# A change to a kernel

A Trainium2 kernel in raw Bass. Each change is traced through the code before it is run; then its result is given, and at the end why.

## The inputs

From the reference program:

~~~python
D_MODEL = 2048
BATCH = 1
SEQ = 256
DEPTH = 2
MIX_WIDTH = D_MODEL
N_MIXERS = 4
GROUP_WIDTH = MIX_WIDTH // N_MIXERS
FN_HEADS = 4
FN_HEAD_DIM = GROUP_WIDTH // FN_HEADS
S5_GROUP_CH = 16
S5_GROUPS = GROUP_WIDTH // S5_GROUP_CH
S5_STATE = 64
HEAD_DIM = 128
ATT_HEADS = GROUP_WIDTH // HEAD_DIM
KV_HEADS = ATT_HEADS // 2
Q_BLOCK = 128
GRID_W = 64
ROPE_THETA = 10000.0
AXIS_ROT_DIM = HEAD_DIM // 2
RW_HEAD_DIM = 64
RW_HEADS = GROUP_WIDTH // RW_HEAD_DIM
RW_DECAY_LORA = 32
RW_AICL_LORA = 32
RW_GATE_LORA = 96
RW_GN_EPS = 64e-5
PEER_HEADS = 8
PEER_KEY_DIM = 128
PEER_HALF = PEER_KEY_DIM // 2
PEER_N_KEYS = 128
PEER_EXPERTS = PEER_N_KEYS * PEER_N_KEYS
PEER_TOPK = 16
PEER_CHUNK = 128
NORM_EPS = 1e-6
COL_SIZES = (GROUP_WIDTH, GROUP_WIDTH, ATT_HEADS * HEAD_DIM, KV_HEADS * HEAD_DIM,
             KV_HEADS * HEAD_DIM, GROUP_WIDTH, GROUP_WIDTH, GROUP_WIDTH, GROUP_WIDTH)
PROJ_WIDTH = sum(COL_SIZES)
kernel_name = 'hymba_style_hybrid_encoder_peer'
~~~

The reference program's inputs, by name, type and shape:

~~~text
x: float32 [1, 256, 2048]
norm_mix: float32 [2, 2048]
w_in: float32 [2, 2048, 4096]
fourier_w: float32 [2, 512, 512]
s5_lam_re: float32 [2, 2, 32, 64]
s5_lam_im: float32 [2, 2, 32, 64]
s5_log_step: float32 [2, 2, 32]
s5_b_re: float32 [2, 2, 32, 64, 16]
s5_b_im: float32 [2, 2, 32, 64, 16]
s5_c_re: float32 [2, 2, 32, 16, 64]
s5_c_im: float32 [2, 2, 32, 16, 64]
s5_d: float32 [2, 32, 16]
s5_w_glu: float32 [2, 512, 512]
attn_q_norm: float32 [2, 128]
attn_k_norm: float32 [2, 128]
rwkv_mu: float32 [2, 4, 2, 512]
rwkv_w0: float32 [2, 2, 512]
rwkv_w1: float32 [2, 2, 512, 32]
rwkv_w2: float32 [2, 2, 32, 512]
rwkv_a0: float32 [2, 2, 512]
rwkv_a1: float32 [2, 2, 512, 32]
rwkv_a2: float32 [2, 2, 32, 512]
rwkv_g1: float32 [2, 512, 96]
rwkv_g2: float32 [2, 96, 512]
rwkv_k_k: float32 [2, 512]
rwkv_k_a: float32 [2, 512]
rwkv_r_k: float32 [2, 8, 64]
rwkv_ln_w: float32 [2, 512]
rwkv_ln_b: float32 [2, 512]
branch_norm: float32 [2, 2048]
w_out: float32 [2, 2048, 2048]
norm_ffn: float32 [2, 2048]
peer_w_query: float32 [2, 2048, 1024]
peer_sub_keys: float32 [2, 8, 2, 128, 64]
peer_u: float32 [2, 16384, 2048]
peer_v: float32 [2, 16384, 2048]
~~~

## The kernel

This version passes the check below. Parts that the changes do not touch are left out, as marked.

~~~python
import math
from contextlib import ExitStack
import numpy as np
import concourse.bass as bass
from concourse import mybir
P = 128
F32 = mybir.dt.float32
U32 = mybir.dt.uint32
ALU = mybir.AluOpType
ACT = mybir.ActivationFunctionType
AX = mybir.AxisListType
DEPTH, SEQ, D = 2, 256, 2048
TB = SEQ // P
KT = D // P
GW = 512
GT = GW // P
# ... lines 17 to 19 left out
HEAD = 128
# ... lines 21 to 23 left out
NCH = SEQ // CH
CPB = P // CH
RH = 64
PEER_H, KEYS, TOPK = 8, 128, 16
EXPERTS = KEYS * KEYS
WRING = 3
TILES = KEYS
# ... lines 31 to 33 left out
DENSE = SEQ - SET * SETS
# ... lines 35 to 46 left out
ROWS = {}
# ... lines 48 to 50 left out
NROWS = sum(n for _, n in ROWS.values())
assert NROWS <= P
MIX_TABLES = ("rot", "cos", "sin", "dft_ch", "dft_seq")
def constants(mixing):
# ... lines 55 to 57 left out
    half = HEAD // 2
# ... lines 59 to 84 left out
    where, at = {}, 0
# ... lines 86 to 88 left out
    return np.concatenate([np.asarray(v, np.float64) for v in parts.values()], 1).astype(np.float32), where
class Steps:
    def __init__(self, engine, own):
        self.engine, self.own, self.count = engine, own, {}
    def __call__(self, instruction, sem=None, wait=True):
        sem = self.own if sem is None else sem
        instruction.then_inc(sem, 1)
        self.count[sem.name] = self.count.get(sem.name, 0) + 1
        if wait:
            self.engine.wait_ge(sem, self.count[sem.name])
def build(nc, t, out):
    _, where = constants(False)
    whole = ExitStack()
    with whole:
        first_sem = []
        def sem(name):
            s = whole.enter_context(nc.semaphore(name))
            first_sem.append(s)
            return s
        def sb(stack, name, shape, dt=F32):
            return stack.enter_context(nc.sbuf_tensor(name, shape, dt))
        def ps(stack, name, shape, dt=F32):
            return stack.enter_context(nc.psum_tensor(name, shape, dt))
        x = sb(whole, "x", [P, TB, D])
        consts = sb(whole, "consts", [P, where["eps_gn"][1]])
        cols = sb(whole, "cols", [P, NROWS + 96])
        pcol = cols[:, 0:NROWS]
        mus = sb(whole, "mus", [P, 16])
        layer_base = sb(whole, "layer_base", [P, 1])
        def c(name, a=None, b=None):
            lo, hi = where[name]
            return consts[:, lo if a is None else lo + a:hi if b is None else lo + b]
# ... lines 121 to 145 stand in the diff
            first = first_group(nc, low)
            mixers(nc, t, layer, sem, sb, ps, c, col, x, pcol, mus, mixT, rwT, ycT, cols, cols_in, first)
            mix.close()
            arena = nc.alloc_sbuf_tensor_at("arena", [P, 9 * 1024], F32, offset=low + 40 * 1024)
            bank = ps(rw, "bank", [P, 8, 512])
            out_w = {"place": arena[:, 0:8192].rearrange("p (i k n) -> p i k n", i=PLACES, k=GT),
                     "in": [sem(f"out_w_in{i}") for i in range(PLACES)], "used": sem("out_w_used")}
            rwkv(nc, t, layer, sem, bank, c, col, x, mus, rwT, ycT, arena, out_w, low, first)
            KB = 1024
            W = nc.alloc_sbuf_tensor_at("ex_W", [P, TILES, DENSE], F32, offset=low)
            sb(rw, "under_W", [P, (low + 80 * KB - nc.sbuf_base) // 4])
            at = lambda name, shape, kb: nc.alloc_sbuf_tensor_at(name, shape, F32, offset=low + kb * KB)
            query = {"w": at("query_w", [P, WRING, KT, P], 16), "skT": at("skT", [P, PEER_H, KEYS], 4),
                     "sk": at("rt_sk", [P, PEER_H, 2, KEYS // 2], 0), "squares": at("rt_squares", [P, GW], 8),
# ... lines 160 to 166 stand in the diff
                def _(sp):
# ... lines 168 to 179 stand in the diff
PARTS = 4
PARTS_BEFORE = 12
PARTS_BATCH = 5
TURN_BANKS = (5, 4, 3, 2, 1, 0)
EL = 16
# ... lines 185 to 198 left out
    V, kq, sk = nc.vector, first["kq"], first["sk"]
# ... lines 200 to 204 left out
    V, kd = nc.vector, first["kd"]
# ... lines 206 to 208 left out
def prepare_keys(nc, do, col, first, i):
    V, kk, kb = nc.vector, first["kk"], first["kb"]
# ... lines 211 to 214 left out
def prepare_decays(nc, do, first, i):
    V, dec, D1, Pc, Pe, pend = nc.vector, decay(first, i), first["D1"], first["Pc"], first["Pe"], first["pend"]
# ... lines 217 to 226 left out
    do(V.reciprocal(first["IP"][:], Pc[:]), wait=False)
# ... lines 228 to 231 left out
def prepare_pairs(nc, do, first, i):
    V, AR, kk = nc.vector, first["AR"][:, i % 2], first["kk"]
    s2 = lambda a: a.rearrange("p (b s) -> p b s", b=TB)
    for d in range(2):
        do(V.scalar_tensor_tensor(AR[:, d, :, 0, :], s2(first["Pe"][:, d, :]), -1.0, s2(kk[:]), ALU.mult, ALU.mult),
           wait=False)
        do(V.tensor_tensor(AR[:, d, :, 1, :], s2(first["Pc"][:, d, :]), s2(first["sr"][:]), ALU.mult), wait=False)
    do(V.tensor_tensor(first["KH"][:], first["kd"][:], first["IP"][:], ALU.mult), wait=False)
    do(V.tensor_tensor(first["BH"][:], first["kb"][:], first["IP"][:], ALU.mult), wait=False)
# ... lines 241 to 248 stand in the diff
                                                                             "turn_out")]
# ... lines 250 to 258 left out
    with ExitStack() as st:
        _, table_at = constants(True)
        tables = sb(st, "mix_tables", [P, 2048])
        def mt(name, a=None, b=None):
            lo, hi = table_at[name]
            return tables[:, lo if a is None else lo + a:hi if b is None else lo + b]
        h = sb(st, "pj_h", [P, D])
        wglu = h[:].rearrange("p (k n) -> p k n", k=GT)
        hT = sb(st, "pj_hT", [P, KT, SEQ])
        piece = sb(st, "pj_piece", [P, 2, KT, PW])
        work = sb(st, "s5_work", [P, 6, 1024])
        BT = sb(st, "s5_BT", [P, 2, 8, P])
        CT = sb(st, "s5_CT", [P, 2, 8, P])
        table = sb(st, "s5_table", [P, 2, 2, 1024])
# ... lines 273 to 279 stand in the diff
        bu, yb, pj_bank = bank[:, 0:4, :], bank[:, 4, :], bank[:, 6:8, :]
        bexp = [work[:, i].rearrange("p (q n) -> p q n", q=32) for i in range(2)]
        cexp = [work[:, 2 + i].rearrange("p (q n) -> p q n", q=8) for i in range(2)]
# ... lines 283 to 300 left out
        low, lowg = first["low"], first["lowg"][0:96]
# ... lines 302 to 304 left out
        with nc.Block() as block:
            @block.sync
            def _(sp):
                for n, u in enumerate(PIECES):
                    if n == 2:
                        for i, name in enumerate(("s5_b_re", "s5_b_im")):
                            sp.dma_start(raw[:, i].rearrange("p (q h) -> p q h", q=32),
                                         t[name][layer].rearrange("d (g e) p h -> (e p) (d g) h", e=2)).then_inc(raw_in, 16)
# ... lines 313 to 322 stand in the diff
                        sp.dma_start(tables[:, 0:table_at["dft_seq"][1]], t["mix_tables"]).then_inc(tables_in, 16)
                    if n == left + 1:
                        sp.wait_ge(bu_mm, 16)
                        sp.dma_start(wf, t["fourier_w"][layer].rearrange("(k p) n -> p k n", p=P)).then_inc(w_four_in, 16)
                        sp.wait_ge(table_ready, 8)
                        for d in range(2):
                            sp.dma_start(w1[:, :, 32 * d:32 * d + 32],
                                         t["rwkv_w1"][layer, d].rearrange("(k p) n -> p k n", p=P)).then_inc(w_low_in, 16)
                            sp.dma_start(w1[:, :, 64 + 32 * d:96 + 32 * d],
                                         t["rwkv_a1"][layer, d].rearrange("(k p) n -> p k n", p=P)).then_inc(w_low_in, 16)
                        sp.dma_start(g1, t["rwkv_g1"][layer].rearrange("(k p) n -> p k n", p=P)).then_inc(w_low_in, 16)
                        for d in range(2):
                            sp.dma_start(w2[32 * d:32 * d + 32, :], t["rwkv_w2"][layer, d]).then_inc(up_in, 16)
                            sp.dma_start(w2[64 + 32 * d:96 + 32 * d, :], t["rwkv_a2"][layer, d]).then_inc(up_in, 16)
                        sp.dma_start(g2, t["rwkv_g2"][layer]).then_inc(up_in, 16)
# ... lines 338 to 358 stand in the diff
                        if r == PARTS - 1:
                            mm.then_inc(piece_mm, 1)
# ... lines 361 to 373 left out
                pe.wait_ge(piece_out, 1)
                pe.wait_ge(turn_out, 8)
                def drive(i, half):
                    ct, d = order[i]
                    if i:
                        pe.wait_ge(x_ready, 2 * i - 1 + half)
                    if ct == 2 and d == 0 and half == 0:
                        pe.wait_ge(piece_out, 2)
                    for j in (2 * half, 2 * half + 1):
                        for part in range(2):
                            mm = mmul(bu[:, j, part * SEQ:part * SEQ + SEQ], BT[32 * j:32 * j + 32, part, d * 4 + ct, :],
                                      mixT[32 * j:32 * j + 32, T_B + ct, :], start=(part == 0), stop=True,
                                      skip_group_check=True)
# ... lines 387 to 476 left out
                def up(ip):
                    for u in (2, 3, 0, 1):
                        o, r = begin(), slice(32 * u, 32 * u + 32)
                        for e in range(2):
                            i = 2 * ip + e
                            mm = mmul(o[:, e * SEQ:e * SEQ + SEQ], w2[r, i * P:i * P + P], low[r, :], start=(e == 0), stop=True,
                                      skip_group_check=True)
# ... lines 484 to 490 left out
                for h_ in range(4):
                    o = begin()
                    for k in range(TB):
                        for b in range(TB):
                            at = k * 256 + b * P
# ... lines 496 to 529 left out
                for a, n in ((0, 2), (2, 1)):
                    o = begin()
                    for g in range(n):
                        for k in range(GT):
                            mm = mmul(o[:, g * SEQ:g * SEQ + SEQ], c("ones"), four(sq[a + g])[:, k, :],
                                      start=(g == 0 and k == 0), stop=(k == GT - 1), skip_group_check=True)
                    end(mm)
                parts(PARTS * left + 2 * PARTS + 1, 3)
            @block.scalar
# ... lines 539 to 548 stand in the diff
                        u = PIECES[n]
                        dst = mixT[:, 2 * u:2 * u + 2] if u < 8 else rwT[:, 2 * u - 16:2 * u - 14]
                        do(A.copy(dst, pj_bank[:, n % 2, :].rearrange("p (m s) -> p m s", m=2)), piece_out)
# ... lines 552 to 589 left out
                for h_ in range(4):
                    for b in range(TB):
                        i = 2 * h_ + b
                        do(A.activation(Pr[:, h_, b, :], S[:, h_, b, :], ACT.Exp, scale=SCALE,
                                        bias=st8[:, 1, i:i + 1], accum_out=st8[:, 2, i:i + 1]), exps_ready, wait=False)
# ... lines 595 to 602 left out
                def gates(ip):
                    for u in (2, 3, 0, 1):
# ... lines 605 to 607 left out
                        for e in range(2):
                            i, src, last = 2 * ip + e, o[:, e * SEQ:e * SEQ + SEQ], unit_out if e else None
                            if u >= 2:
                                do(A.activation(rate(first, i)[:, d], src.rearrange("p (n k) -> p n k", n=4), ACT.Sigmoid,
                                                bias=col("a0", 4 * d + i)), last)
# ... lines 613 to 638 left out
            def _(pool):
                do = Steps(pool, pool_own)
                G = nc.gpsimd
                pool.wait_ge(factor_ready, 2)
                for i, (ct, d) in enumerate(order):
                    q0 = d * 16 + ct * 4
                    lo = lambda k: factor[:, 0, k, q0:q0 + 4].unsqueeze(2).to_broadcast([P, 4, EL, EL])
                    hi = lambda k: factor[:, 1, k, q0:q0 + 4].unsqueeze(3).to_broadcast([P, 4, EL, EL])
                    q4 = lambda a: a.rearrange("p (j m n) -> p j m n", j=4, m=EL)
                    if i == 1:
                        pool.wait_ge(c_ready, 1)
                    if i >= 2:
                        pool.wait_ge(x_ready, 2 * (i - 1))
                    Tc, Ts = q4(table[:, i % 2, 0]), q4(table[:, i % 2, 1])
                    do(G.tensor_tensor(Tc, lo(0), hi(0), ALU.mult), wait=False)
                    do(G.tensor_tensor(q4(tmp[:]), lo(1), hi(1), ALU.mult))
                    do(G.tensor_tensor(Tc, Tc, q4(tmp[:]), ALU.subtract))
                    do(G.tensor_tensor(Ts, lo(1), hi(0), ALU.mult), wait=False)
                    do(G.tensor_tensor(q4(tmp[:]), lo(0), hi(1), ALU.mult))
                    do(G.tensor_tensor(Ts, Ts, q4(tmp[:]), ALU.add), table_ready)
            @block.vector
# ... lines 660 to 681 stand in the diff
                    do(V.memset(factor[:, f, 1, :, 0:1], 0.0), cols_ready, wait=False)
                mu = col("mu", 0, 32).rearrange("p (i s g) -> p i s g", i=4, s=2)
                m4 = mus[:].rearrange("p (i g) -> p i g", i=4)
                do(V.tensor_tensor(m4, mu[:, :, 0, :], mu[:, :, 1, :], ALU.add))
                do(V.tensor_scalar(mus[:], mus[:], -1.0, 1.0, ALU.mult, ALU.add), wait=False)
# ... lines 687 to 851 left out
    V, src = nc.vector, rwT[:, 4 * kind + i, :]
# ... lines 853 to 877 left out
        mm = nc.tensor.matmul(bank[:, out_bank(n) + b, :], ycT[:, br * GT + k, b * P:b * P + P],
                              out_w["place"][:, i % PLACES, k, :], start=(br == (2 if n else 0) and k == 0),
                              stop=(br == 3 and k == GT - 1), skip_group_check=True)
    if last == TB * GT:
        mm.then_inc(out_w["used"], 1)
def rwkv(nc, t, layer, sem, bank, c, col, x, mus, rwT, ycT, arena, out_w, base, first):
# ... lines 884 to 888 left out
    def at(events, i, name):
        return i * len(events) + events.index(name) + 1
    kq_ready, kq_mm, root_out, prepared = [sem("rw_" + n) for n in ("kq", "kq_mm", "kk_root", "prepared")]
    pe_ev, act_ev, dve_ev = sem("rw_pe"), sem("rw_act"), sem("rw_dve")
    state_mm, out_mm, state_ready, y_ready = sem("rw_state_mm"), sem("rw_out_mm"), sem("rw_state"), sem("rw_y_ready")
    branch_own, branches_ready = sem("rw_branch_own"), sem("rw_branches")
    stat_mm, root_ready, sqd_ready = sem("rw_stat_mm"), sem("rw_root"), sem("rw_sqd")
    dve_own, act_own, sq_d_ready = sem("rw_dve_own"), sem("rw_act_own"), sem("rw_sq_d")
# ... lines 897 to 907 left out
    diag = spare[:].rearrange("p a s -> p (a s)").rearrange("p (d n k) -> p d n k", d=2, n=NCH)
    sr, sk, sv, kk, kq, kd, kb, Pc, IP = [first[n] for n in ("sr", "sk", "sv", "kk", "kq", "kd", "kb", "Pc", "IP")]
# ... lines 910 to 927 left out
    with nc.Block() as block:
        @block.sync
        def _(sp):
            for m in range(CHUNKS):
                u, br = divmod(m, 2)
                if m >= 4:
                    sp.wait_ge(chunk_used, m - 3)
                sp.dma_start(chunk[m % 4], t["w_out"][layer][br * GW:(br + 1) * GW, unit_cols(u)]
                             .rearrange("(k p) n -> p k n", p=P)).then_inc(chunk_in[m % 4], 16)
            sp.wait_ge(pe_ev, at(PE_EV, GT - 1, "gh1"))
            for i in range(EARLY + PLACES):
                out_piece(nc, t, layer, out_w, sp, i)
# ... lines 940 to 1134 left out
        def _(pool):
            do = Steps(pool, branch_own)
            G = nc.gpsimd
            for g in range(3):
                four = ycT[:, 4 * g:4 * g + 4, :]
                do(G.tensor_tensor(four, four, rstd[:, g, :].unsqueeze(1).to_broadcast([P, 4, SEQ]), ALU.mult))
                do(G.tensor_tensor(four, four, col("branch", 4 * g, 4).unsqueeze(2).to_broadcast([P, 4, SEQ]), ALU.mult),
                   branches_ready)
        @block.scalar
        def _(act):
            do = Steps(act, act_own)
            A = nc.scalar
# ... lines 1147 to 1238 left out
                        do(V.tensor_tensor(mats["W"][:, d], mats["NT"][:, d],
                                           c("ident").unsqueeze(1).to_broadcast([P, 4, P]), ALU.add), wait=False)
# ... lines 1241 to 1255 left out
                        do(V.tensor_tensor(jk(mats["W"], d), bank[:, (0 if name == "w4" else 4) + d, :],
                                           jk(mats["W"], d), ALU.add), dve_ev, wait=False)
# ... lines 1258 to 1330 left out
        mm = nc.tensor.matmul(bank[:, h % 2, 0:SEQ], query["w"][:, h % WRING, k, :], hT[k // 4][:, k % 4, :], start=(k == 0),
                              stop=(k == KT - 1), skip_group_check=True)
    return mm
def route(nc, t, layer, sem, sb, bank, c, col, x, ycT, hT, query, out_w):
    small_in, x_added, turn_mm = sem("rt_small_in"), sem("rt_x"), sem("rt_turn_mm")
    sums_ready, sum_ready, rms_ready = sem("rt_sums"), sem("rt_sum"), sem("rt_rms")
    hT_ready, sk_mm, sk_out = sem("rt_hT"), sem("rt_sk_mm"), sem("rt_sk_out")
    dve_own, act_own = sem("rt_dve"), sem("rt_act")
    with ExitStack() as st:
        sk, skT, rms, squares = query["sk"], query["skT"], query["rms"], query["squares"]
        ssq = sb(st, "rt_ssq", [P, 2, 4])
        with nc.Block() as block:
            @block.sync
            def _(sp):
                sp.dma_start(sk[:], t["peer_sub_keys"][layer].rearrange("h e k d -> k h e d")).then_inc(small_in, 16)
                for i in range(EARLY + PLACES, len(OUT_PIECES)):
                    out_piece(nc, t, layer, out_w, sp, i)
                for h in range(WRING):
                    query_piece(nc, t, layer, query, sp, h)
            @block.tensor
            def _(pe):
                tr = nc.tensor.transpose
                def turn(g):
                    pe.wait_ge(x_added, 2 * g + 2)
                    a = 6 if g == 3 else out_bank(g)
                    for b in range(TB):
                        for k in range(4):
                            mm = tr(bank[:, a + b, k * P:k * P + P], x[:, b, (4 * g + k) * P:(4 * g + k + 1) * P], c("ident"))
                    mm.then_inc(turn_mm, 1)
                for i in range(EARLY, len(OUT_PIECES)):
                    if i == len(OUT_PIECES) - 2:
                        pe.wait_ge(small_in, 16)
                        pe.wait_ge(x_added, 2)
                        for h in range(PEER_H):
                            mm = tr(bank[:, 6 + h // 4, h % 4 * P:h % 4 * P + P], sk[:, h].rearrange("p e d -> p (e d)"),
                                    c("ident"))
                        mm.then_inc(sk_mm, 1)
                    if i == len(OUT_PIECES) - 1:
                        pe.wait_ge(sk_out, 2)
                        turn(0)
                        turn(1)
                    out_products(nc, out_w, bank, pe, ycT, i, 0, TB * GT)
                turn(2)
                pe.wait_ge(query["w_in"][0], 16)
                pe.wait_ge(hT_ready, 2)
                query_products(nc, query, bank, hT, 0, 0, 8)
                turn(3)
                pe.wait_ge(hT_ready, 3)
                query_products(nc, query, bank, hT, 0, 8, 12)
            @block.scalar
            def _(act):
                do = Steps(act, act_own)
                A = nc.scalar
                for g in range(4):
                    if g == 2:
                        act.wait_ge(sk_mm, 1)
                        for i in range(2):
                            do(A.copy(skT[:, 4 * i:4 * i + 4].rearrange("p h k -> p (h k)"), bank[:, 6 + i, :]), sk_out)
                    for b in range(TB):
                        act.wait_ge(x_added, 2 * g + b + 1)
                        do(A.activation(squares[:], x[:, b, g * GW:(g + 1) * GW], ACT.Square,
                                        accum_out=ssq[:, b, g:g + 1]), sums_ready)
                act.wait_ge(sum_ready, 1)
                do(A.activation(rms[:, 1], rms[:, 0], ACT.Sqrt, scale=1.0 / D, bias=c("eps")), rms_ready)
            @block.vector
            def _(dve):
                do = Steps(dve, dve_own)
                V = nc.vector
                def turned(g):
                    dve.wait_ge(turn_mm, g + 1)
                    a = 6 if g == 3 else out_bank(g)
                    do(V.tensor_tensor(hT[g].rearrange("p k (b s) -> p b k s", b=TB),
                                       bank[:, a:a + 2, :].rearrange("p b (k s) -> p b k s", k=4),
                                       col("norm_ffn", 4 * g, 4).unsqueeze(1).unsqueeze(3).to_broadcast([P, TB, 4, P]),
                                       ALU.mult), hT_ready)
                for g in range(4):
                    if g == 3:
                        turned(0)
                        turned(1)
                    dve.wait_ge(out_w["used"], block_done(g))
                    for b in range(TB):
                        xs = x[:, b, g * GW:(g + 1) * GW]
                        do(V.tensor_tensor(xs, bank[:, out_bank(g) + b, :], xs, ALU.add), x_added)
                turned(2)
                turned(3)
                dve.wait_ge(sums_ready, 8)
                do(V.tensor_reduce(rms[:, 0], ssq[:], AX.X, ALU.add), sum_ready)
                dve.wait_ge(rms_ready, 1)
                do(V.reciprocal(rms[:, 2], rms[:, 1]))
# ... lines 1420 to 1424 left out
    return sum(16 if i >= rows_ahead(0) else 32 for i in range(n % RING, n + 1, RING))
# ... lines 1426 to 1432 stand in the diff
    best_ready, exp_ready, picks_ready, picks_mm, picks_out = [sem("ex_" + n) for n in ("best", "exp", "picks", "picks_mm",
# ... lines 1434 to 1437 left out
                                                                                          "gelu", "sums")]
# ... lines 1439 to 1444 stand in the diff
        score = at("score", [P, TB * PEER_H, 2, KEYS], 40)
        ring = sb(st, "ex_tile", [P, SLOTS, KT * P])
        place = sb(st, "ex_row", [P, RING, D])
        h_wide = sb(st, "ex_h_wide", [P, D])
        four = sb(st, "ex_four", [P, 4, P])
        scratch = nc.sbuf_base
# ... lines 1451 to 1479 left out
        with nc.Block() as block:
            @block.sync
            def _(sp):
                def u_tile(i, slot, free):
                    if free is not None:
                        sp.wait_ge(tile_mm, free)
                    sp.dma_start(ring[:, slot, :], t["peer_uT"][layer, i].rearrange("p k e -> p (k e)"))\
                        .then_inc(tile_in[slot], 16)
                for h in range(WRING, PEER_H):
                    sp.wait_ge(q_mm, h - WRING + 1)
                    query_piece(nc, t, layer, query, sp, h)
                sp.dma_start(cols[:], t["cols"][layer + 1]).then_inc(cols_in, 16)
                whole_laps = TILES // SLOTS
                for i in range(SLOTS):
                    u_tile(i, i, None)
                with sp.Fori(1, whole_laps) as lap:
                    for e in range(SLOTS):
# ... lines 1497 to 1502 stand in the diff
                    s, table, step = n // (2 * STEPS), n // STEPS % 2, n % STEPS
                    if n >= RING:
                        pool.wait_ge(place_free, n - RING + 1)
                    if n >= rows_ahead(0):
                        nc.gpsimd.indirect_dma_start(
                            out=place[:, n % RING, :], out_offset=None, in_=whole_rows[table][:, :],
                            in_offset=bass.IndirectOffsetOnAxis(ap=rows[:, s, 2, step:step + 1], axis=0))\
                            .then_inc(row_in[n % RING], 16)
                        return
                    for half in range(2):
                        nc.gpsimd.indirect_dma_start(
# ... lines 1514 to 1516 left out
                            .then_inc(row_in[n % RING], 16)
                def v_tile(j):
# ... lines 1519 to 1522 left out
                    nc.gpsimd.indirect_dma_start(
                        out=ring[:, slot, :], out_offset=None, in_=whole_rows[1][:, :],
                        in_offset=bass.IndirectOffsetOnAxis(ap=wanted[:, j:j + 1], axis=0),
                        bounds_check=DEPTH * EXPERTS - 1, oob_is_err=False).then_inc(v_in[slot], 16)
# ... lines 1527 to 1534 left out
            def _(pe):
                mmul, tr = nc.tensor.matmul, nc.tensor.transpose
# ... lines 1537 to 1620 left out
                for j in range(TILES):
                    i = TILES + j
                    pe.wait_ge(v_in[i % SLOTS], layer * (16 * ((TILES - 1 - j % SLOTS) // SLOTS + 1)) + 16 * (j // SLOTS + 1))
# ... lines 1624 to 1629 left out
                    for m in range(KT):
# ... lines 1631 to 1633 left out
                        mm = mmul(bank[:, at_, lo:lo + DENSE], ring[:, i % SLOTS, m * P:m * P + P], W[:, j, :],
                                  start=(j == 0 and m % 3 == 0), stop=(j == TILES - 1), skip_group_check=True)
                        if j == TILES - 1 and (m % 3 == 2 or m == KT - 1):
                            mm.then_inc(out_mm, 1)
                    if j < TILES - 1:
# ... lines 1639 to 1654 stand in the diff
                def scores_out(h):
                    act.wait_ge(score_mm, h + 1)
                    for b in range(TB):
                        A.activation(score[:, b * PEER_H + h], bank[:, 2:4, b * P:b * P + P], ACT.Copy,
                                     scale=query["rms"][:, 2, b:b + 1]).then_inc(score_out, 1)
# ... lines 1660 to 1665 left out
                def tile(j):
# ... lines 1667 to 1669 left out
                    if n:
                        if j >= FIRST + 2:
                            act.wait_ge(tile_times, j - FIRST - 1)
                        last = A.activation(act_w[:, j % 2, 0:n], a[:, 0:n], ACT.Gelu)
                    if n < DENSE:
                        last = A.activation(W[:, j, n:DENSE], a[:, n:DENSE], ACT.Gelu)
                    last.then_inc(tile_out, 1)
# ... lines 1677 to 1694 left out
                for j in range(TILES):
# ... lines 1696 to 1705 left out
                    if 0 <= g < GROUPS:
                        act.wait_ge(gates_mm, g + 1)
                        src = bank[:, G_BANKS[g % len(G_BANKS)], :].rearrange("p (c e) -> p e c", c=GROUP)
                        A.copy(W[:, j:TILES, GROUP * g:GROUP * g + GROUP], src[:, j:TILES, :]).then_inc(gates_put, 1)
# ... lines 1710 to 1722 left out
                for i in range(6):
                    act.wait_ge(out_mm, i + 1)
# ... lines 1725 to 1730 stand in the diff
                V = nc.vector
                def top16(values, out_v, out_i):
                    rest = left[:, 0:values.shape[-1]]
# ... lines 1734 to 1829 left out
                    do(V.tensor_copy(wide[:, b, :], query["rms"][:, 2, b:b + 1].to_broadcast([P, P])),
                       rms_wide if b else None, wait=False)
# ... lines 1832 to 1858 left out
                for j in range(FIRST, TILES):
# ... lines 1860 to 1870 left out
                    V.tensor_tensor(W[:, j, 0:n], W[:, j, 0:n], act_w[:, j % 2, 0:n], ALU.mult).then_inc(tile_times, 1)
# ... lines 1872 to 1879 left out
                for n in range(served(TILES - 1), ROWS_IN):
# ... lines 1881 to 1883 left out
                        fold_add(1, (n - FOLD_1_AT) // 2)
# ... lines 1885 to 1899 stand in the diff
        "branch_norm", "w_out", "norm_ffn", "peer_w_query", "peer_sub_keys", "peer_u", "peer_v"]
_SMALL = ["norm_mix", "norm_ffn", "rwkv_mu", "rwkv_w0", "rwkv_a0", "rwkv_k_k", "rwkv_k_a", "rwkv_r_k", "rwkv_ln_w",
          "rwkv_ln_b", "branch_norm", "s5_d", "attn_q_norm", "attn_k_norm", "s5_lam_re", "s5_lam_im", "s5_log_step"]
def columns(inputs):
    small = [np.asarray(inputs[n], np.float32) for n in _SMALL]
# ... lines 1905 to 1911 left out
def kernel(**inputs):
# ... lines 1913 to 1915 left out
    arrays = {f"in_{n}": np.ascontiguousarray(inputs[n]) for n in _INS if n not in _SMALL}
# ... lines 1917 to 1922 stand in the diff
    build(nc, t, out)
    r = run_bass_kernel_spmd(nc, [arrays], core_ids=[0])
    return r.results[0]["out_x"]
~~~

## The check

Each version is built for the chip and then run in the instruction-level simulator with its race detector on. The run must end, and the outputs must be finite and agree with the reference within bounds. A version can fail by a data race, a semaphore race, a deadlock, NaN or inf, wrong values, a read of memory that it has not written, or a refusal by the build. The simulator fills memory that was never written with NaN and refuses most reads of bytes that still belong to an earlier tile.

## Change 1, to the kernel above

~~~diff
--- before.py
+++ after.py
@@ -121,25 +121,16 @@
         def col(name, i=0, n=1):
             at = ROWS[name][0] + i
             return pcol[:, at:at + n]
-        loaded, base_set, stored, cols_in = sem("loaded"), sem("base_set"), sem("stored"), sem("cols_in")
-        with nc.Block() as block:
-            @block.sync
-            def _(sp):
-                sp.dma_start(consts[:], t["consts"]).then_inc(loaded, 16)
-                sp.dma_start(cols[:], t["cols"][0]).then_inc(cols_in, 16)
-                sp.dma_start(x[:], t["x"][0].rearrange("(b p) d -> p b d", p=P)).then_inc(loaded, 16)
-                sp.wait_ge(loaded, 32)
-            @block.vector
-            def _(dve):
-                dve.memset(layer_base[:], 0.0).then_inc(base_set, 1)
-                dve.wait_ge(base_set, 1)
+        cols_in = sem("cols_in")
+        low = -(-nc.sbuf_base // 32) * 32 + 16 * SEQ * 4
+        open_layer(nc, t, sem, ps, c, col, x, consts, cols, layer_base, cols_in, low)
         row_in = [sem(f"row_in{i}") for i in range(RING)]
         v_in = [sem(f"v_in{i}") for i in range(SLOTS)]
         kept = len(first_sem)
         with nc.Fori(0, DEPTH) as layer:
             rw = ExitStack()
             ycT = sb(rw, "ycT", [P, 16, SEQ])
-            low = nc.sbuf_base
+            assert low == nc.sbuf_base
             rwT = sb(rw, "rwT", [P, 16, SEQ])
             mix = ExitStack()
             mixT = sb(mix, "mixT", [P, 16, SEQ])
@@ -160,7 +151,7 @@
                      "rms": sb(rw, "rms", [P, 3, TB]), "w_in": [sem(f"query_in{i}") for i in range(WRING)]}
             hT = [ycT[:, 4 * g:4 * g + 4] for g in range(4)]
             route(nc, t, layer, sem, sb, bank, c, col, x, ycT, hT, query, out_w)
-            experts(nc, t, layer, sem, sb, bank, c, x, hT, query, W, low, layer_base, row_in, v_in, cols, cols_in)
+            experts(nc, t, layer, sem, sb, bank, c, col, x, hT, query, W, low, layer_base, row_in, v_in, cols, cols_in, out)
             rw.close()
             with nc.Block() as block:
                 @block.sync
@@ -168,12 +159,93 @@
                     numbers = [s.num for s in first_sem[kept:]]
                     assert numbers == list(range(numbers[0], numbers[0] + len(numbers)))
                     sp.sem_clear(range(numbers[0], numbers[-1] + 1))
+def next_layer(nc, low):
+    at = lambda name, shape, kb: nc.alloc_sbuf_tensor_at("nx_" + name, [P] + shape, F32, offset=low + kb * 1024)
+    return {"diag": at("diag", [TB, P], 40), "ssq": at("ssq", [TB, 4], 42), "rms": at("rms", [TB, 2], 43),
+            "squares": at("squares", [TB, 2, 1024], 16), "hT": at("hT", [KT, SEQ], 48), "piece": at("piece", [2, KT, PW], 64)}
+NX_BANKS = ((6, 7, 2, 3), (4, 5, 0, 1))
+NX_ON_ACT = (1, 2)
+def load_first_pieces(nc, t, layer, nx, engine, pieces_in):
+    for n in range(2):
+        engine.dma_start(nx["piece"][:, n], t["w_first"][layer, n]).then_inc(pieces_in, 16)
+def square_half(nc, nx, x, b, half):
+    return nc.scalar.activation(nx["squares"][:, b, half, :], x[:, b, half * 1024:half * 1024 + 1024], ACT.Square,
+                                accum_out=nx["ssq"][:, b, half:half + 1])
+def sum_halves(nc, nx, b):
+    return nc.vector.tensor_tensor(nx["ssq"][:, b, 2:3], nx["ssq"][:, b, 0:1], nx["ssq"][:, b, 1:2], ALU.add)
+def root(nc, nx, c, b):
+    return nc.scalar.activation(nx["rms"][:, b, 0:1], nx["ssq"][:, b, 2:3], ACT.Sqrt, scale=1.0 / D, bias=c("eps"))
+def diagonal(nc, nx, do, c, b, ready):
+    do(nc.vector.reciprocal(nx["rms"][:, b, 1:2], nx["rms"][:, b, 0:1]))
+    do(nc.vector.tensor_scalar(nx["diag"][:, b, :], c("ident"), nx["rms"][:, b, 1:2], None, ALU.mult), ready, wait=False)
+def turn_normed(nc, nx, bank, x, b, done):
+    for g in range(4):
+        for k in range(4):
+            mm = nc.tensor.matmul(bank[:, NX_BANKS[b][g], k * P:k * P + P], x[:, b, (4 * g + k) * P:(4 * g + k + 1) * P],
+                                  nx["diag"][:, b, :], start=(k == 0), stop=True, skip_group_check=True)
+        mm.then_inc(done, 1)
+def gain_on_dve(nc, nx, bank, col, b, g):
+    return nc.vector.tensor_tensor(nx["hT"][:, 4 * g:4 * g + 4, b * P:b * P + P],
+                                   bank[:, NX_BANKS[b][g], :].rearrange("p (k s) -> p k s", k=4),
+                                   col("norm_mix", 4 * g, 4).unsqueeze(2).to_broadcast([P, 4, P]), ALU.mult)
+def gain_on_act(nc, nx, bank, col, b, g):
+    for k in range(4):
+        last = nc.scalar.activation(nx["hT"][:, 4 * g + k, b * P:b * P + P], bank[:, NX_BANKS[b][g], k * P:k * P + P],
+                                    ACT.Copy, scale=col("norm_mix", 4 * g + k))
+    return last
+def open_layer(nc, t, sem, ps, c, col, x, consts, cols, layer_base, cols_in, low):
+    x_in = [sem(f"op_x_in{b}") for b in range(TB)]
+    consts_in, pieces_in, base_set = sem("op_consts_in"), sem("op_pieces_in"), sem("op_base")
+    squared, summed, rooted, diag_ready = [sem("op_" + n) for n in ("squared", "summed", "rooted", "diag")]
+    turned, dve_own = sem("op_turned"), sem("op_dve")
+    nx = next_layer(nc, low)
+    with ExitStack() as st:
+        bank = ps(st, "op_bank", [P, 8, 512])
         with nc.Block() as block:
             @block.sync
             def _(sp):
-                sp.dma_start(out[0].rearrange("(b p) d -> p b d", p=P), x[:]).then_inc(stored, 16)
-                sp.wait_ge(cols_in, 16 * (DEPTH + 1))
-                sp.wait_ge(stored, 16)
+                for b in range(TB):
+                    sp.dma_start(x[:, b, :], t["x"][0, b * P:b * P + P, :]).then_inc(x_in[b], 16)
+                    if b == 0:
+                        sp.dma_start(consts[:], t["consts"]).then_inc(consts_in, 16)
+                sp.dma_start(cols[:], t["cols"][0]).then_inc(cols_in, 16)
+                load_first_pieces(nc, t, 0, nx, sp, pieces_in)
+                sp.wait_ge(pieces_in, 32)
+            @block.tensor
+            def _(pe):
+                for b in range(TB):
+                    pe.wait_ge(diag_ready, b + 1)
+                    turn_normed(nc, nx, bank, x, b, turned)
+            @block.scalar
+            def _(act):
+                act.wait_ge(consts_in, 16)
+                nc.scalar.activation(nx["ssq"][:, 0, 3:4], c("eps"), ACT.Sqrt)
+                for b in range(TB):
+                    act.wait_ge(x_in[b], 16)
+                    for half in range(2):
+                        square_half(nc, nx, x, b, half).then_inc(squared, 1)
+                    act.wait_ge(summed, b + 1)
+                    root(nc, nx, c, b).then_inc(rooted, 1)
+                act.wait_ge(cols_in, 16)
+                for g in NX_ON_ACT:
+                    act.wait_ge(turned, 4 + g + 1)
+                    gain_on_act(nc, nx, bank, col, 1, g)
+            @block.vector
+            def _(dve):
+                do = Steps(dve, dve_own)
+                dve.memset(layer_base[:], 0.0).then_inc(base_set, 1)
+                for b in range(TB):
+                    dve.wait_ge(squared, 2 * b + 2)
+                    do(sum_halves(nc, nx, b), summed)
+                    dve.wait_ge(rooted, b + 1)
+                    diagonal(nc, nx, do, c, b, diag_ready)
+                dve.wait_ge(cols_in, 16)
+                for b in range(TB):
+                    for g in range(4):
+                        if b == 0 or g not in NX_ON_ACT:
+                            dve.wait_ge(turned, 4 * b + g + 1)
+                            do(gain_on_dve(nc, nx, bank, col, b, g), wait=False)
+                dve.wait_ge(base_set, 1)
 PW = 256
 PIECES = [T_B // 2, T_B // 2 + 1] + list(range(T_B // 2)) + list(range(T_B // 2 + 2, T_R // 2)) \
     + [T_RZ // 2, T_RZ // 2 + 1] + list(range(T_R // 2, T_RZ // 2))
@@ -241,8 +313,7 @@
 def mixers(nc, t, layer, sem, sb, ps, c, col, x, pcol, mus, mixT, rwT, ycT, cols, cols_in, first):
     piece_in = [sem(f"pj_piece_in{i}") for i in range(2)]
     cols_ready, tables_in = sem("pj_cols_ready"), sem("mix_tables_in")
-    h_ready, hT_mm, hT_ready = sem("pj_h_ready"), sem("pj_hT_mm"), sem("pj_hT_ready")
-    rms_ready, piece_mm, piece_out = sem("pj_rms"), sem("pj_mm"), sem("pj_out")
+    piece_mm, piece_out = sem("pj_mm"), sem("pj_out")
     s5_act, s5_arg, pool_own = sem("pj_s5_act"), sem("pj_s5_arg"), sem("pj_pool")
     dve_own, act_own = sem("pj_dve"), sem("pj_act")
     raw_in, wglu_in, exp_ready, turn_mm, turn_out = [sem("s5_" + n) for n in ("raw_in", "wglu_in", "exp", "turn_mm",
@@ -273,7 +344,6 @@
         tmp = sb(st, "s5_tmp", [P, 1024])
         factor = sb(st, "s5_factor", [P, 2, 2, 32, EL])
         v = sb(st, "s5_v", [P, 24, 32])
-        ssq = sb(st, "pj_ssq", [P, 8])
         raw = table[:, 1].rearrange("p a (b n) -> p (a b) n", b=2)
         y = ycT[:, 4:8, :]
         bank = ps(st, "pj_bank", [P, 8, 512])
@@ -313,10 +383,10 @@
                         for i, name in enumerate(("s5_c_re", "s5_c_im")):
                             sp.dma_start(raw[:, 2 + i].rearrange("p (q n) -> p q n", q=8),
                                          t[name][layer].rearrange("d (q g) h p -> (g h) (d q) p", q=GT)).then_inc(raw_in, 16)
-                        sp.wait_ge(hT_mm, 8)
                         sp.dma_start(wglu, t["s5_w_glu"][layer].rearrange("(k p) n -> p k n", p=P)).then_inc(wglu_in, 16)
-                    if n >= 2:
-                        sp.wait_ge(piece_mm, n - 1)
+                    if n < 2:
+                        continue
+                    sp.wait_ge(piece_mm, n - 1)
                     sp.dma_start(piece[:, n % 2], t["w_in"][layer][:, u * PW:(u + 1) * PW]
                                  .rearrange("(k p) n -> p k n", p=P)).then_inc(piece_in[n % 2], 16)
                     if n == 6:
@@ -338,21 +408,13 @@
             @block.tensor
             def _(pe):
                 mmul, tr = nc.tensor.matmul, nc.tensor.transpose
-                for b in range(TB):
-                    pe.wait_ge(h_ready, b + 1)
-                    for k in range(KT):
-                        mm = tr(bank[:, 4 * b + k // 4, k % 4 * P:k % 4 * P + P], h[:, k * P:k * P + P], c("ident"))
-                        if k % 4 == 3:
-                            mm.then_inc(hT_mm, 1)
-                pe.wait_ge(hT_ready, 8)
                 def parts(first, count):
                     for part in range(first, min(first + count, PARTS * len(PIECES))):
                         n, r = divmod(part, PARTS)
                         m, kh = divmod(r, 2)
-                        if r == 0:
-                            pe.wait_ge(piece_in[n % 2], 16 * (n // 2 + 1))
-                            if n >= 2:
-                                pe.wait_ge(piece_out, n - 1)
+                        if r == 0 and n >= 2:
+                            pe.wait_ge(piece_in[n % 2], 16 * (n // 2))
+                            pe.wait_ge(piece_out, n - 1)
                         for k in range(8 * kh, 8 * kh + 8):
                             mm = mmul(pj_bank[:, n % 2, m * SEQ:m * SEQ + SEQ], piece[:, n % 2, k, m * P:m * P + P],
                                       hT[:, k, :], start=(m == 0 and k == 0), stop=(k == KT - 1), skip_group_check=True)
@@ -539,10 +601,6 @@
             def _(act):
                 do = Steps(act, act_own)
                 A = nc.scalar
-                for b in range(TB):
-                    do(A.activation(work[:, 0:2, :].rearrange("p a n -> p (a n)"), x[:, b, :], ACT.Square,
-                                    accum_out=ssq[:, b:b + 1]))
-                    do(A.activation(ssq[:, 2 + b:3 + b], ssq[:, b:b + 1], ACT.Sqrt, scale=1.0 / D, bias=c("eps")), rms_ready)
                 def pieces(first, last):
                     for n in range(first, last):
                         act.wait_ge(piece_mm, n + 1)
@@ -660,22 +718,7 @@
             def _(dve):
                 do = Steps(dve, dve_own)
                 V = nc.vector
-                for b in range(TB):
-                    dve.wait_ge(rms_ready, b + 1)
-                    do(V.reciprocal(ssq[:, 4 + b:5 + b], ssq[:, 2 + b:3 + b]))
-                    if b:
-                        dve.wait_ge(hT_mm, 4)
-                    do(V.tensor_scalar(h[:], x[:, b, :], ssq[:, 4 + b:5 + b], None, ALU.mult), h_ready)
-                    if b == 0:
-                        dve.wait_ge(cols_in, layer * 16 + 16)
-                        do(V.tensor_copy(v[:, 0:3], cols[:, NROWS:NROWS + 96].rearrange("p (a b) -> p a b", a=3)), cols_ready)
-                for b in range(TB):
-                    for q in range(4):
-                        dve.wait_ge(hT_mm, 4 * b + q + 1)
-                        do(V.tensor_tensor(hT[:, 4 * q:4 * q + 4, b * P:b * P + P],
-                                           bank[:, 4 * b + q, :].rearrange("p (k s) -> p k s", k=4),
-                                           col("norm_mix", 4 * q, 4).unsqueeze(2).to_broadcast([P, 4, P]), ALU.mult),
-                           hT_ready, wait=False)
+                do(V.tensor_copy(v[:, 0:3], cols[:, NROWS:NROWS + 96].rearrange("p (a b) -> p a b", a=3)), cols_ready)
                 do(V.tensor_copy(v[:, 23], v[:, 2]), s5_arg)
                 for f in range(2):
                     do(V.memset(factor[:, f, 0, :, 0:1], 1.0), wait=False)
@@ -1426,7 +1469,7 @@
 def served(j):
     gated = min(max(j - FIRST + 1, 0), GROUPS)
     return BEFORE + gated + max(j - FIRST - GROUPS + 1, 0) * 3 // 4
-def experts(nc, t, layer, sem, sb, bank, c, x, hT, query, W, low, layer_base, row_in, v_in, cols, cols_in):
+def experts(nc, t, layer, sem, sb, bank, c, col, x, hT, query, W, low, layer_base, row_in, v_in, cols, cols_in, out):
     q_mm, q_out, score_mm, score_out = [sem("ex_" + n) for n in ("q_mm", "q_out", "score_mm", "score_out")]
     rms_wide, rms_mm, h_scaled = sem("ex_rms_wide"), sem("ex_rms_mm"), sem("ex_h_scaled")
     tile_in, tile_mm, tile_out = [sem(f"ex_tile_in{i}") for i in range(SLOTS)], sem("ex_tile_mm"), sem("ex_tile_out")
@@ -1439,6 +1482,9 @@
     index_ready = sem("ex_index")
     wide_mm, wide_out, fold_mm, fold_added = [sem("ex_" + n) for n in ("wide_mm", "wide_out", "fold_mm", "fold_added")]
     out_mm, out_out, back_mm, x_added, dve_own = [sem("ex_" + n) for n in ("out_mm", "out_out", "back_mm", "x_added", "dve")]
+    pieces_in, stored, squared, summed = [sem("nx_" + n) for n in ("pieces_in", "stored", "squared", "summed")]
+    rooted, diag_ready, turned = [sem("nx_" + n) for n in ("rooted", "diag", "turned")]
+    nx = next_layer(nc, low)
     with ExitStack() as st:
         at = lambda name, shape, kb, dt=F32: nc.alloc_sbuf_tensor_at(name, shape, dt, offset=int(low + kb * 1024))
         qT, wide = at("ex_qT", [P, 2, SEQ], 10), at("ex_rms_w", [P, TB, P], 12)
@@ -1497,6 +1543,13 @@
                         u_tile(lap * SLOTS + e, e, lap * SLOTS + (e + 1 - SLOTS))
                 for i in range(whole_laps * SLOTS, TILES):
                     u_tile(i, i % SLOTS, i + 1 - SLOTS)
+                sp.wait_ge(out_mm, 6)
+                load_first_pieces(nc, t, layer + 1, nx, sp, pieces_in)
+                for b in range(TB):
+                    sp.wait_ge(x_added, 4 * b + 4)
+                    sp.dma_start(out[0, b * P:b * P + P, :], x[:, b, :]).then_inc(stored, 16)
+                sp.wait_ge(pieces_in, 32)
+                sp.wait_ge(stored, 32)
             @block.gpsimd
             def _(pool):
                 def gather(n):
@@ -1639,16 +1692,20 @@
                         mm.then_inc(tile_mm, 1)
                 for n in range(4):
                     fold(2, n)
+                pe.wait_ge(out_out, 6)
                 for n in range(2 * 4):
-                    g, b = divmod(n, 2)
+                    b, g = divmod(n, 4)
                     count = min(P, DENSE - b * P)
-                    pe.wait_ge(out_out, max((4 * g + 3) // 3, n % 6 if n < 6 else 0) + 1)
                     if n >= 6:
                         pe.wait_ge(x_added, n - 5)
                     for k in range(4):
                         mm = tr(bank[0:count, OUT_BANKS[n % 6], k * P:k * P + P], outT[:, 4 * g + k, b * P:b * P + count],
                                 c("ident"))
                     mm.then_inc(back_mm, 1)
+                for b in range(TB):
+                    pe.wait_ge(x_added, 4 * b + 4)
+                    pe.wait_ge(diag_ready, b + 1)
+                    turn_normed(nc, nx, bank, x, b, turned)
             @block.scalar
             def _(act):
                 A = nc.scalar
@@ -1725,6 +1782,22 @@
                     n = min(3, KT - 3 * i)
                     A.copy(outT[:, 3 * i:3 * i + n, :].rearrange("p a s -> p (a s)"), bank[:, OUT_BANKS[i], 0:n * DENSE])\
                         .then_inc(out_out, 1)
+                def squares(b, half):
+                    act.wait_ge(x_added, 4 * b + 2 * half + 2)
+                    square_half(nc, nx, x, b, half).then_inc(squared, 1)
+                A.activation(nx["ssq"][:, 0, 3:4], c("eps"), ACT.Sqrt)
+                squares(0, 0)
+                squares(0, 1)
+                squares(1, 0)
+                act.wait_ge(summed, 1)
+                root(nc, nx, c, 0).then_inc(rooted, 1)
+                squares(1, 1)
+                act.wait_ge(summed, 2)
+                root(nc, nx, c, 1).then_inc(rooted, 1)
+                act.wait_ge(cols_in, layer * 16 + 32)
+                for g in NX_ON_ACT:
+                    act.wait_ge(turned, 4 + g + 1)
+                    gain_on_act(nc, nx, bank, col, 1, g)
             @block.vector
             def _(dve):
                 do = Steps(dve, dve_own)
@@ -1885,15 +1958,32 @@
                     serve(n)
                 for n in range(4):
                     fold_add(2, n)
-                for n in range(2 * 4):
-                    g, b = divmod(n, 2)
+                def x_add(n):
+                    b, g = divmod(n, 4)
                     count = min(P, DENSE - b * P)
                     dve.wait_ge(back_mm, n + 1)
                     xs = x[0:count, b, g * GW:g * GW + GW]
                     V.tensor_tensor(xs, bank[0:count, OUT_BANKS[n % 6], :], xs, ALU.add).then_inc(x_added, 1)
-                V.tensor_scalar(layer_base[:], layer_base[:], float(EXPERTS), None, ALU.add).then_inc(x_added, 1)
-                dve.wait_ge(x_added, 2 * 4 + 1)
+                do(V.tensor_scalar(layer_base[:], layer_base[:], float(EXPERTS), None, ALU.add), wait=False)
                 dve.wait_ge(fold_added, 4 * SETS)
+                for n in range(6):
+                    x_add(n)
+                dve.wait_ge(squared, 2)
+                do(sum_halves(nc, nx, 0), summed, wait=False)
+                x_add(6)
+                x_add(7)
+                dve.wait_ge(rooted, 1)
+                diagonal(nc, nx, do, c, 0, diag_ready)
+                dve.wait_ge(squared, 4)
+                do(sum_halves(nc, nx, 1), summed, wait=False)
+                dve.wait_ge(rooted, 2)
+                diagonal(nc, nx, do, c, 1, diag_ready)
+                dve.wait_ge(cols_in, layer * 16 + 32)
+                for b in range(TB):
+                    for g in range(4):
+                        if b == 0 or g not in NX_ON_ACT:
+                            dve.wait_ge(turned, 4 * b + g + 1)
+                            do(gain_on_dve(nc, nx, bank, col, b, g), wait=False)
 _INS = ["x", "norm_mix", "w_in", "fourier_w", "s5_lam_re", "s5_lam_im", "s5_log_step", "s5_b_re", "s5_b_im", "s5_c_re",
         "s5_c_im", "s5_d", "s5_w_glu", "attn_q_norm", "attn_k_norm", "rwkv_mu", "rwkv_w0", "rwkv_w1", "rwkv_w2", "rwkv_a0",
         "rwkv_a1", "rwkv_a2", "rwkv_g1", "rwkv_g2", "rwkv_k_k", "rwkv_k_a", "rwkv_r_k", "rwkv_ln_w", "rwkv_ln_b",
@@ -1917,6 +2007,12 @@
     arrays["in_cols"] = columns(inputs)
     u = np.asarray(inputs["peer_u"]).reshape(DEPTH, TILES, KEYS, KT, P)
     arrays["in_peer_uT"] = np.ascontiguousarray(u.transpose(0, 1, 4, 3, 2))
+    first = np.zeros((DEPTH + 1, 2, P, KT, PW), np.float32)
+    for a in range(DEPTH):
+        for n in range(2):
+            w = np.asarray(inputs["w_in"][a])[:, PIECES[n] * PW:(PIECES[n] + 1) * PW]
+            first[a, n] = w.reshape(KT, P, PW).transpose(1, 0, 2)
+    arrays["in_w_first"] = first
     arrays["in_consts"], arrays["in_mix_tables"] = constants(False)[0], constants(True)[0]
     t = {n[3:]: nc.dram_tensor(n, a.shape, mybir.dt.from_np(a.dtype), kind="ExternalInput").ap() for n, a in arrays.items()}
     out = nc.dram_tensor("out_x", (1, SEQ, D), F32, kind="ExternalOutput").ap()
~~~

### Trace

1. Hunks in order.
- build: the load block gives way to `open_layer`; `low` is computed ahead as aligned `sbuf_base` plus 16 KiB (the size of `ycT`).
- Loop head: `assert low == nc.sbuf_base`.
- `experts` gains `col`, `out`.
- New helpers: tensors `nx_diag` (low+40K), `nx_ssq` (+42K), `nx_rms` (+43K), `nx_squares` (+16K to +32K), `nx_hT` (+48K to +64K), `nx_piece` (+64K to +96K); banks (6,7,2,3),(4,5,0,1); `op_*` semaphores. The final store block goes.
- mixers: `h_ready`, `hT_mm`, `hT_ready`, `rms_ready`, `pj_ssq` removed; pieces 0 and 1 are no longer loaded; `piece_in` counts drop by 16; the PE, ACT and DVE norm code is removed; the `cols_in` wait is removed.
- experts: `nx_*` semaphores, first pieces and stores on SP, back transposes reordered as `b, g = divmod(n, 4)`, next layer's norm on PE, ACT, DVE.
- Host: `in_w_first` with DEPTH+1 entries, the last zero.

2. The assert. `ycT` is 16·256·4 = 16384 bytes. `layer_base` leaves `sbuf_base` possibly unaligned, hence the rounding to 32. The assert holds if `ycT` is placed at that boundary; the allocator is not printed.

3. Addresses against mixers. From `low`: `rwT` 0 to 16K, `mixT` 16K to 32K, `mix_tables` 2048·4 = 8K, 32K to 40K, `pj_h` 40K to 48K, `pj_hT` 16·256·4 = 16K, 48K to 64K, `pj_piece` 2·16·256·4 = 32K, 64K to 96K. These match `nx_hT` and `nx_piece`, provided `first_group` takes no stack space; its lines are left out.

4. Who writes `pj_hT` and `pj_piece` under those names? Does the address match make the reads valid? Before, `hT` in mixers was written by the removed `V.tensor_tensor(hT[:, 4 * q:4 * q + 4, ...` and `piece[:, 0]` by the SP load at n = 0. After the change, mixers still holds `hT = sb(st, "pj_hT", [P, KT, SEQ])` and `piece = sb(st, "pj_piece", ...)`, unchanged. No printed line writes `pj_hT` any more. The SP loop does `if n < 2: continue`, and the load for n = 2 into `piece[:, 0]` waits `piece_mm >= 1`, which needs the products of piece 0 first. The first PE work, `parts` with n = 0, r = 0, has no wait and issues `mmul(pj_bank[...], piece[:, 0, 0, 0:128], hT[:, 0, :])`. Those bytes were last written through `nx_piece` (by `load_first_pieces`) and `nx_hT` (by `gain_on_dve`, `gain_on_act`), different tensors. The passing code's aliases show the other shape: `arena`, `W` and `query` tensors are placed by offset and then written and read under one handle. `next_layer` is never called in mixers. So the first matmul of layer 0 reads bytes that still belong to an earlier tile, which the simulator refuses. This is certain on every schedule.

5. `open_layer` semaphores. b = 0: ACT waits `x_in[0] >= 16`, two squares bring `squared` to 2, DVE sums (`summed` 1), ACT root (`rooted` 1), DVE reciprocal with an own-semaphore wait, then `diag_ready` 1; PE runs 16 matmuls, `turned` 1 to 4. b = 1: `squared` 4, `summed` 2, `rooted` 2, `diag_ready` 2, `turned` 5 to 8. DVE waits for `turned` 1,2,3,4,5,8; ACT for 6,7. All are reachable. Each `x_in[b]` and `consts_in` has one DMA; `pieces_in` is waited only at its full 32. PE reads `x[:, b]` after `diag_ready`, which follows `x_in[b]` through ACT and DVE; `c("ident")` follows `consts_in` by the same chain.

6. PSUM in `turn_normed`. Out is `x_blockᵀ @ diag`, 128 columns, four per bank. `start=(k == 0)` clears the bank's bits; the Trainium skill, page "PSUM — Partial Sum Buffer", states that later matmuls without the flag overwrite where the bit is clear, and the four column ranges are disjoint. Block 0 uses banks 6,7,2,3, block 1 uses 4,5,0,1; ACT reads 5 and 0, DVE reads 4 and 1. No bank has two engines at once, since each reader waits for the increment on the bank's last matmul.

7. The warm-up `Sqrt` writes `ssq[:, 0, 3:4]`, a column nothing reads; the squares write columns 0 and 1 and four separate `squares` slices. `gain_on_act` carries no increment; its completion rests on the block's end, as do the `wait=False` gains. The Trainium skill does not say what a block's end waits for, so this stays open and ranks below step 4.

8. Mixers counts. Slot 0 now receives n = 2, 4, …: at n = 2 the count is 16 = 16·(2//2), at n = 3 slot 1 holds 16, at n = 4 slot 0 holds 32. These agree. `wglu` overwrites `pj_h`, whose bytes `nx_diag`, `nx_ssq`, `nx_rms` used in the previous block only. `cols` is waited at 16 in `open_layer` and at `layer * 16 + 32` in `experts`: 32, then 48, one load per layer, so the removed wait is covered. `cols_in` is made before `kept` and survives the clear.

9. Experts tail. SP loads `nx_piece` after `out_mm >= 6`; `W` spans low to low+80K at most and the last reader of its part over `nx_piece` is the final `j = TILES - 1` matmul, the sixth increment. What `experts` allocates over low+80K to +96K (after `rms` and `score` placement, `ring` is the first stack tensor) is read by those same matmuls, and so is finished by then. Where `outT` lies against `nx_squares` is in left-out lines.

10. `x_added` now counts 8: n = 0..3 for b = 0, 4..7 for b = 1. `squares(0,0)` waits 2, `(0,1)` 4, `(1,0)` 6, `(1,1)` 8. DVE adds 0..5, waits `squared >= 2` (needs 4, met), sums, adds 6 and 7, which need PE's waits for `x_added` 1 and 2. ACT's root 0 needs `summed` 1, then `squares(1,1)` needs 8, which DVE gives before waiting for `rooted`. No cycle forms. PE turns b = 0 after `x_added >= 4` into banks 6,7,2,3 and after `diag_ready >= 1`, which DVE raises behind `x_add(7)`; `OUT_BANKS` is not printed. The two stores are waited at 32, and the second layer's stores rewrite `out` behind that wait. `w_first[layer + 1]` reaches index 2, inside DEPTH+1 entries.

11. Weighing. The counts close, and the open items (assert, `OUT_BANKS`, `outT`, block-end completion) rest on unprinted lines or arise later. The one finding shown by printed lines is step 4: the first projection matmul reads `pj_piece` and `pj_hT`, not yet written under those names, right after `open_layer`. The forecast is a refused read of bytes belonging to an earlier tile.

Verdict before the run: it reads memory that it has not written, or goes out of bounds (chance of passing: 22 in 100).

### Result

The version read memory that it had not written, or went out of bounds.

~~~text
RuntimeError: Attempt to read data for sbuf tensor pj_piece (id: 48) accessed memory that's potentially conflicting with
  - nx_piece_54 (line 163, 
~~~

## Trying a fix

Step 4 found it: the read of pj_piece (id 48) is the projection matmul's, and nx_piece_54 is a handle built through next_layer, whose `at` lambda the cut message places at line 163. pj_hT has the same slip. Writers and reader need one handle for each tensor.

~~~diff
--- before.py
+++ after.py
@@ -124,5 +124,6 @@
         cols_in = sem("cols_in")
         low = -(-nc.sbuf_base // 32) * 32 + 16 * SEQ * 4
-        open_layer(nc, t, sem, ps, c, col, x, consts, cols, layer_base, cols_in, low)
+        nx = next_layer(nc, low)
+        open_layer(nc, t, sem, ps, c, col, x, consts, cols, layer_base, cols_in, nx)
         row_in = [sem(f"row_in{i}") for i in range(RING)]
         v_in = [sem(f"v_in{i}") for i in range(SLOTS)]
@@ -136,5 +137,5 @@
             mixT = sb(mix, "mixT", [P, 16, SEQ])
             first = first_group(nc, low)
-            mixers(nc, t, layer, sem, sb, ps, c, col, x, pcol, mus, mixT, rwT, ycT, cols, cols_in, first)
+            mixers(nc, t, layer, sem, sb, ps, c, col, x, pcol, mus, mixT, rwT, ycT, cols, cols_in, first, nx)
             mix.close()
             arena = nc.alloc_sbuf_tensor_at("arena", [P, 9 * 1024], F32, offset=low + 40 * 1024)
@@ -152,5 +153,5 @@
             hT = [ycT[:, 4 * g:4 * g + 4] for g in range(4)]
             route(nc, t, layer, sem, sb, bank, c, col, x, ycT, hT, query, out_w)
-            experts(nc, t, layer, sem, sb, bank, c, col, x, hT, query, W, low, layer_base, row_in, v_in, cols, cols_in, out)
+            experts(nc, t, layer, sem, sb, bank, c, col, x, hT, query, W, low, layer_base, row_in, v_in, cols, cols_in, out, nx)
             rw.close()
             with nc.Block() as block:
@@ -194,10 +195,9 @@
                                     ACT.Copy, scale=col("norm_mix", 4 * g + k))
     return last
-def open_layer(nc, t, sem, ps, c, col, x, consts, cols, layer_base, cols_in, low):
+def open_layer(nc, t, sem, ps, c, col, x, consts, cols, layer_base, cols_in, nx):
     x_in = [sem(f"op_x_in{b}") for b in range(TB)]
     consts_in, pieces_in, base_set = sem("op_consts_in"), sem("op_pieces_in"), sem("op_base")
     squared, summed, rooted, diag_ready = [sem("op_" + n) for n in ("squared", "summed", "rooted", "diag")]
     turned, dve_own = sem("op_turned"), sem("op_dve")
-    nx = next_layer(nc, low)
     with ExitStack() as st:
         bank = ps(st, "op_bank", [P, 8, 512])
@@ -311,5 +311,5 @@
     do(V.tensor_tensor(first["KH"][:], first["kd"][:], first["IP"][:], ALU.mult), wait=False)
     do(V.tensor_tensor(first["BH"][:], first["kb"][:], first["IP"][:], ALU.mult), wait=False)
-def mixers(nc, t, layer, sem, sb, ps, c, col, x, pcol, mus, mixT, rwT, ycT, cols, cols_in, first):
+def mixers(nc, t, layer, sem, sb, ps, c, col, x, pcol, mus, mixT, rwT, ycT, cols, cols_in, first, nx):
     piece_in = [sem(f"pj_piece_in{i}") for i in range(2)]
     cols_ready, tables_in = sem("pj_cols_ready"), sem("mix_tables_in")
@@ -336,6 +336,7 @@
         h = sb(st, "pj_h", [P, D])
         wglu = h[:].rearrange("p (k n) -> p k n", k=GT)
-        hT = sb(st, "pj_hT", [P, KT, SEQ])
-        piece = sb(st, "pj_piece", [P, 2, KT, PW])
+        sb(st, "pj_hT", [P, KT, SEQ])
+        sb(st, "pj_piece", [P, 2, KT, PW])
+        hT, piece = nx["hT"], nx["piece"]
         work = sb(st, "s5_work", [P, 6, 1024])
         BT = sb(st, "s5_BT", [P, 2, 8, P])
@@ -1470,5 +1471,5 @@
     gated = min(max(j - FIRST + 1, 0), GROUPS)
     return BEFORE + gated + max(j - FIRST - GROUPS + 1, 0) * 3 // 4
-def experts(nc, t, layer, sem, sb, bank, c, col, x, hT, query, W, low, layer_base, row_in, v_in, cols, cols_in, out):
+def experts(nc, t, layer, sem, sb, bank, c, col, x, hT, query, W, low, layer_base, row_in, v_in, cols, cols_in, out, nx):
     q_mm, q_out, score_mm, score_out = [sem("ex_" + n) for n in ("q_mm", "q_out", "score_mm", "score_out")]
     rms_wide, rms_mm, h_scaled = sem("ex_rms_wide"), sem("ex_rms_mm"), sem("ex_h_scaled")
@@ -1485,5 +1486,4 @@
     pieces_in, stored, squared, summed = [sem("nx_" + n) for n in ("pieces_in", "stored", "squared", "summed")]
     rooted, diag_ready, turned = [sem("nx_" + n) for n in ("rooted", "diag", "turned")]
-    nx = next_layer(nc, low)
     with ExitStack() as st:
         at = lambda name, shape, kb, dt=F32: nc.alloc_sbuf_tensor_at(name, shape, dt, offset=int(low + kb * 1024))
~~~

One set of nx tensors, made before the loop, is now written by open_layer and experts and read by mixers, so pieces and normed activations keep their owner in both layers. The two stack allocations remain with their handles unused, leaving later addresses and the total unchanged. Semaphore counts do not move. The risks are left-out lines that place other tensors over these ranges, and a race in the experts tail that the first fault hid; both look smaller than the cure. Chance of passing: 77 in 100.

The patched version passed the check.

The run confirms that one `nx` handle for writer and reader satisfies the check, and that nothing else in the change fails it; the patched version was not run on a chip. By the printed sizes the matmuls likely read the same bytes as before, so the patch likely only quiets the check. It gives up no overlap and no part of the change. The `hT` edit was not run apart from the `piece` edit.

## Why change 1 failed

The rule comes from the check: most reads through one tensor of bytes last written through another are refused. Before the change, SP loaded pieces 0 and 1 and DVE wrote `hT` through the same tensors that the matmuls read.

By the printed sizes `pj_hT` starts at low+48K and `pj_piece` at low+64K, the offsets of the `nx` tensors, if `first_group` takes no stack space. The matmuls then read the same bytes either way, so likely only the checker objects (not run on a chip).

The trace in hindsight. Step 4 decided it, and its finding holds. The run did not report its second case, `pj_hT`, separately; the patched version mends both.

Steps 2 and 3 rested on the unprinted allocator and `first_group`; step 4 took `parts` as the first PE work across left-out lines; step 9 rested on the unprinted `SLOTS` and `outT`; step 10 on `OUT_BANKS`.

The run started, so the assert held. The message confirms an overlap of the two tensors, not that their offsets are equal. As cut, it does not say which of the two calls of `next_layer` made `nx_piece_54`, nor in which layer the read came, so step 4's placing of the fault at the first matmul of layer 0 rests on the code. The patched version leaves the tail's waits and the reliance on the block's end unchanged and passes, which settles those doubts for the simulator only.

To carry over. When a change moves the producer of an SBUF buffer into an earlier block and places it with `alloc_sbuf_tensor_at`, check that the consumer reads through the very handle that was written. For most reads, an equal offset under a second tensor, or a second call of the allocating helper, does not satisfy the simulator's ownership check.
